# Where the weight stream keeps the low half of each split weight block

A Trainium2 kernel in Tile, reviewed for correctness before it was run.

## The reference

~~~python
import math
import jax, jax.numpy as jnp
from jax import lax
import numpy as np
D_MODEL = 1024
BATCH = 1
SEQ = 256
DEPTH = 2
HEAD_DIM = 64
ROT_DIM = HEAD_DIM // 4
ROPE_THETA = 500000.0
DIFF_HEADS = 4
DIFF_VDIM = 2 * HEAD_DIM
SB_HEADS = 8
MOBA_HEADS = 8
MOBA_BLOCK = 256
MOBA_TOPK = 3
MOBA_Q_CHUNK = 64
Q_BLOCK = 128
FFN_DIM = 2816
NORM_EPS = 1e-6
DIFF_QK_W = DIFF_HEADS * 2 * HEAD_DIM
DIFF_W = DIFF_HEADS * DIFF_VDIM
SB_W = SB_HEADS * HEAD_DIM
MOBA_W = MOBA_HEADS * HEAD_DIM
IN_SIZES = (DIFF_QK_W, DIFF_QK_W, DIFF_W, SB_W, SB_W, SB_W, MOBA_W, MOBA_W, MOBA_W, D_MODEL, D_MODEL, D_MODEL)
IN_W = 3 * (DIFF_QK_W + DIFF_QK_W // 2) + 3 * SB_W + 3 * MOBA_W - 3 * (DIFF_QK_W // 2) + 3 * D_MODEL - 3 * DIFF_QK_W + DIFF_QK_W * 2 + DIFF_W
kernel_name = "hybrid_diff_stickbreak_moba_macaron"
def rms_norm(x, gain):
    xf = x.astype(jnp.float32)
    y = xf * lax.rsqrt(jnp.mean(xf * xf, axis=-1, keepdims=True) + NORM_EPS)
    return (y * gain.astype(jnp.float32)).astype(x.dtype)
def swiglu(x, wg, wu, wd):
    return (jax.nn.silu(x @ wg) * (x @ wu)) @ wd
def rope_tables(seq_len):
    pos = jnp.arange(seq_len, dtype=jnp.float32)
    inv_freq = ROPE_THETA ** (-jnp.arange(0, ROT_DIM, 2, dtype=jnp.float32) / ROT_DIM)
    ang = pos[:, None] * inv_freq[None, :]
    return jnp.cos(ang), jnp.sin(ang)
def partial_rope(x, cos, sin):
    half = ROT_DIM // 2
    c = cos.astype(x.dtype)
    s = sin.astype(x.dtype)
    x1 = x[..., :half]
    x2 = x[..., half:ROT_DIM]
    return jnp.concatenate([x1 * c - x2 * s, x2 * c + x1 * s, x[..., ROT_DIM:]], axis=-1)
def split_heads(t, n_heads):
    b, s, _ = t.shape
    return t.reshape(b, s, n_heads, -1).transpose(0, 2, 1, 3)
def merge_heads(t):
    b, h, s, d = t.shape
    return t.transpose(0, 2, 1, 3).reshape(b, s, h * d)
def sweep_blocks(fn, n_blocks):
    out = lax.map(fn, jnp.arange(n_blocks))
    n, b, h, blk, d = out.shape
    return out.transpose(1, 2, 0, 3, 4).reshape(b, h, n * blk, d)
def diff_attention(q, k, v, lam, cos, sin):
    seq = q.shape[3]
    q = partial_rope(q, cos, sin)
    k = partial_rope(k, cos, sin)
    scale = HEAD_DIM ** -0.5
    kpos = jnp.arange(seq)
    lam = lam.astype(jnp.float32)
    def block(i):
        q0 = i * Q_BLOCK
        qb = lax.dynamic_slice_in_dim(q, q0, Q_BLOCK, axis=3)
        logits = jnp.einsum('bhmqd,bhmkd->bhmqk', qb, k).astype(jnp.float32) * scale
        qpos = q0 + jnp.arange(Q_BLOCK)
        causal = kpos[None, :] <= qpos[:, None]
        p = jax.nn.softmax(jnp.where(causal, logits, -jnp.inf), axis=-1)
        w = p[:, :, 0] - lam * p[:, :, 1]
        return jnp.einsum('bhqk,bhkd->bhqd', w.astype(v.dtype), v)
    return sweep_blocks(block, seq // Q_BLOCK)
def stick_breaking_attention(q, k, v):
    seq = q.shape[2]
    scale = HEAD_DIM ** -0.5
    kpos = jnp.arange(seq)
    def block(i):
        q0 = i * Q_BLOCK
        qb = lax.dynamic_slice_in_dim(q, q0, Q_BLOCK, axis=2)
        z = jnp.einsum('bhqd,bhkd->bhqk', qb, k).astype(jnp.float32) * scale
        qpos = q0 + jnp.arange(Q_BLOCK)
        strict = kpos[None, :] < qpos[:, None]
        log_keep = jnp.where(strict, jax.nn.log_sigmoid(-z), 0.0)
        shifted = jnp.concatenate([log_keep[..., 1:], jnp.zeros_like(log_keep[..., :1])], axis=-1)
        log_surv = lax.cumsum(shifted, axis=3, reverse=True)
        w = jnp.where(strict, jnp.exp(jax.nn.log_sigmoid(z) + log_surv), 0.0)
        return jnp.einsum('bhqk,bhkd->bhqd', w.astype(v.dtype), v)
    return sweep_blocks(block, seq // Q_BLOCK)
def moba_attention(q, k, v, cos, sin):
    b, h, seq, hd = q.shape
    q = partial_rope(q, cos, sin)
    k = partial_rope(k, cos, sin)
    nb = -(-seq // MOBA_BLOCK)
    pad = nb * MOBA_BLOCK - seq
    kp = jnp.pad(k, ((0, 0), (0, 0), (0, pad), (0, 0)))
    vp = jnp.pad(v, ((0, 0), (0, 0), (0, pad), (0, 0)))
    kblk = kp.reshape(b, h, nb, MOBA_BLOCK, hd)
    vblk = vp.reshape(b, h, nb, MOBA_BLOCK, hd)
    kmean = jnp.mean(kblk, axis=3)
    topk = min(MOBA_TOPK, nb)
    scale = hd ** -0.5
    blk_ids = jnp.arange(nb)
    gather = jax.vmap(jax.vmap(lambda a, idx: a[idx]))
    def chunk(i):
        q0 = i * MOBA_Q_CHUNK
        qb = lax.dynamic_slice_in_dim(q, q0, MOBA_Q_CHUNK, axis=2)
        qpos = q0 + jnp.arange(MOBA_Q_CHUNK)
        own = q0 // MOBA_BLOCK
        gate = jnp.einsum('bhqd,bhnd->bhqn', qb, kmean).astype(jnp.float32)
        gate = jnp.where(blk_ids < own, gate, -jnp.inf)
        _, idx = lax.top_k(gate, topk)
        ksel = gather(kblk, idx)
        vsel = gather(vblk, idx)
        past_ok = jnp.arange(topk) < own
        lp = jnp.einsum('bhqd,bhqrkd->bhqrk', qb, ksel).astype(jnp.float32) * scale
        lp = jnp.where(past_ok[:, None], lp, -jnp.inf).reshape(b, h, MOBA_Q_CHUNK, topk * MOBA_BLOCK)
        kown = lax.dynamic_slice_in_dim(kp, own * MOBA_BLOCK, MOBA_BLOCK, axis=2)
        vown = lax.dynamic_slice_in_dim(vp, own * MOBA_BLOCK, MOBA_BLOCK, axis=2)
        lo = jnp.einsum('bhqd,bhkd->bhqk', qb, kown).astype(jnp.float32) * scale
        own_pos = own * MOBA_BLOCK + jnp.arange(MOBA_BLOCK)
        lo = jnp.where(own_pos[None, :] <= qpos[:, None], lo, -jnp.inf)
        p = jax.nn.softmax(jnp.concatenate([lp, lo], axis=-1), axis=-1)
        pp = p[..., :topk * MOBA_BLOCK].reshape(b, h, MOBA_Q_CHUNK, topk, MOBA_BLOCK).astype(v.dtype)
        po = p[..., topk * MOBA_BLOCK:].astype(v.dtype)
        return (jnp.einsum('bhqrk,bhqrkd->bhqd', pp, vsel)
                + jnp.einsum('bhqk,bhkd->bhqd', po, vown))
    return sweep_blocks(chunk, seq // MOBA_Q_CHUNK)
def hybrid_mixer(h, w_in, w_diff_o, w_sb_o, w_moba_o, w_out,
                 lq1, lk1, lq2, lk2, diff_g, lambda_init, cos, sin):
    b, s, _ = h.shape
    proj = h @ w_in
    offsets = np.cumsum(IN_SIZES)[:-1].tolist()
    (dq, dk, dv, sq, sk, sv, mq, mk, mv, g_diff, g_sb, g_moba) = jnp.split(proj, offsets, axis=-1)
    dq = dq.reshape(b, s, DIFF_HEADS, 2, HEAD_DIM).transpose(0, 2, 3, 1, 4)
    dk = dk.reshape(b, s, DIFF_HEADS, 2, HEAD_DIM).transpose(0, 2, 3, 1, 4)
    lam = (jnp.exp(jnp.sum(lq1.astype(jnp.float32) * lk1.astype(jnp.float32)))
           - jnp.exp(jnp.sum(lq2.astype(jnp.float32) * lk2.astype(jnp.float32))) + lambda_init)
    a_out = diff_attention(dq, dk, split_heads(dv, DIFF_HEADS), lam, cos, sin)
    a_out = merge_heads(rms_norm(a_out, diff_g) * (1.0 - lambda_init))
    b_out = merge_heads(stick_breaking_attention(split_heads(sq, SB_HEADS),
                                                 split_heads(sk, SB_HEADS),
                                                 split_heads(sv, SB_HEADS)))
    c_out = merge_heads(moba_attention(split_heads(mq, MOBA_HEADS),
                                       split_heads(mk, MOBA_HEADS),
                                       split_heads(mv, MOBA_HEADS), cos, sin))
    merged = (jax.nn.sigmoid(g_diff) * (a_out @ w_diff_o)
              + jax.nn.sigmoid(g_sb) * (b_out @ w_sb_o)
              + jax.nn.sigmoid(g_moba) * (c_out @ w_moba_o))
    return merged @ w_out
def setup_inputs(seed: int = 0) -> dict:
    key = jax.random.key(seed)
    ks = jax.random.split(key, 24)
    f32 = jnp.float32
    def nrm(k, shape, fan_in):
        return jax.random.normal(k, shape, f32) * (fan_in ** -0.5)
    def gain(k, shape):
        return 1.0 + 0.02 * jax.random.normal(k, shape, f32)
    L, D = DEPTH, D_MODEL
    return {
        "x": jax.random.normal(ks[0], (BATCH, SEQ, D), f32),
        "w_in": nrm(ks[1], (L, D, IN_W), D),
        "w_diff_o": nrm(ks[2], (L, DIFF_W, D), DIFF_W),
        "w_sb_o": nrm(ks[3], (L, SB_W, D), SB_W),
        "w_moba_o": nrm(ks[4], (L, MOBA_W, D), MOBA_W),
        "w_out": nrm(ks[5], (L, D, D), D),
        "lam_q1": 0.1 * jax.random.normal(ks[6], (L, HEAD_DIM), f32),
        "lam_k1": 0.1 * jax.random.normal(ks[7], (L, HEAD_DIM), f32),
        "lam_q2": 0.1 * jax.random.normal(ks[8], (L, HEAD_DIM), f32),
        "lam_k2": 0.1 * jax.random.normal(ks[9], (L, HEAD_DIM), f32),
        "diff_norm_g": gain(ks[10], (L, DIFF_VDIM)),
        "ffn1_wg": nrm(ks[11], (L, D, FFN_DIM), D),
        "ffn1_wu": nrm(ks[12], (L, D, FFN_DIM), D),
        "ffn1_wd": nrm(ks[13], (L, FFN_DIM, D), FFN_DIM),
        "ffn2_wg": nrm(ks[14], (L, D, FFN_DIM), D),
        "ffn2_wu": nrm(ks[15], (L, D, FFN_DIM), D),
        "ffn2_wd": nrm(ks[16], (L, FFN_DIM, D), FFN_DIM),
        "g_ffn1_pre": gain(ks[17], (L, D)),
        "g_ffn1_post": gain(ks[18], (L, D)),
        "g_mix_pre": gain(ks[19], (L, D)),
        "g_mix_post": gain(ks[20], (L, D)),
        "g_ffn2_pre": gain(ks[21], (L, D)),
        "g_ffn2_post": gain(ks[22], (L, D)),
    }
def reference(x, w_in, w_diff_o, w_sb_o, w_moba_o, w_out, lam_q1, lam_k1, lam_q2, lam_k2,
              diff_norm_g, ffn1_wg, ffn1_wu, ffn1_wd, ffn2_wg, ffn2_wu, ffn2_wd,
              g_ffn1_pre, g_ffn1_post, g_mix_pre, g_mix_post, g_ffn2_pre, g_ffn2_post):
    cos, sin = rope_tables(x.shape[1])
    for l in range(DEPTH):
        lambda_init = 0.8 - 0.6 * math.exp(-0.3 * l)
        x = x + 0.5 * rms_norm(swiglu(rms_norm(x, g_ffn1_pre[l]), ffn1_wg[l], ffn1_wu[l], ffn1_wd[l]),
                               g_ffn1_post[l])
        mixed = hybrid_mixer(rms_norm(x, g_mix_pre[l]), w_in[l], w_diff_o[l], w_sb_o[l], w_moba_o[l],
                             w_out[l], lam_q1[l], lam_k1[l], lam_q2[l], lam_k2[l], diff_norm_g[l],
                             lambda_init, cos, sin)
        x = x + rms_norm(mixed, g_mix_post[l])
        x = x + 0.5 * rms_norm(swiglu(rms_norm(x, g_ffn2_pre[l]), ffn2_wg[l], ffn2_wu[l], ffn2_wd[l]),
                               g_ffn2_post[l])
    return x
_drawn_inputs = setup_inputs
def setup_inputs(seed=0):
    import zlib
    import numpy as np
    out = dict(_drawn_inputs(seed))
    spreads = {}
    factors = {'lam_q2': 3.227,
     'diff_norm_g': 3.524,
     'g_ffn1_post': 3.798,
     'g_mix_post': 2.82,
     'g_ffn2_pre': 4.358,
     'g_ffn2_post': 18.982}
    for name, (base, spread) in spreads.items():
        noise = np.random.default_rng([zlib.crc32(name.encode()), seed]).standard_normal(out[name].shape)
        drawn = base * np.exp(spread * noise) if base else spread * noise
        out[name] = __import__('jax').numpy.asarray(drawn.astype(out[name].dtype))
    for name, factor in factors.items():
        out[name] = (out[name] * factor).astype(out[name].dtype)
    return out
~~~

## The kernel before

This version passed the check below.

~~~python
import itertools
import math
from contextlib import ExitStack
import concourse.bass as bass
import concourse.tile as tile
from concourse import mybir
from concourse._compat import with_exitstack
F32 = mybir.dt.float32
F32R = mybir.dt.float32r
BF16 = mybir.dt.bfloat16
AF = mybir.ActivationFunctionType
ALU = mybir.AluOpType
AX = mybir.AxisListType
PSUM = bass.MemoryType.PSUM
P = 128
D = 1024
KD = D // P
SEQ = 256
NT = SEQ // P
L = 2
FF = 2816
FC = 256
NFC = FF // FC
HEADS = 8
HD = 64
ROT = 16
EPS = 1e-6
BIG = 1.0e30
BLK = 2048
FFN_BLKS = 3 * NFC
IN_CHUNKS = 15
MIX_BLKS = 2 * IN_CHUNKS + 6 + 4
LAYER_BLKS = 2 * FFN_BLKS + MIX_BLKS
HALF = BLK // 2
W_BUFS = 5
RAW_BUFS = 5
AHEAD = 4
LAG = 3
WARM = 18
SECOND_HALF = 2
CONSTANTS = 24
START = 5
SOON = 200
DMA_SUMS = ()
REST_HEADS, REST_GATE, REST_FFN = 6, 3, 4
REST_STICK, REST_STICK_EXP, REST_DIFF, REST_MOBA, REST_MAPS, REST_NORM = 9, 4, 5, 4, 4, 7
HALVES = (slice(0, D // 2), slice(D // 2, D))
C_ID, C_MS, C_MZ, C_TRI, C_ONE, C_ROPE = 0, 128, 256, 384, 512, 640
C_W = C_ROPE + NT * 2 * ROT
class Stream:
    def __init__(self, nc, wall, raw, wp, uses):
        self.nc, self.wall, self.raw, self.wp = nc, wall, raw, wp
        self.uses, self.now = uses, 0
        self.last = {k: n for n, k in enumerate(uses)}
        self.items = list(dict.fromkeys(k for k in uses if k is not None))
        self.first = {}
        for n, k in enumerate(uses):
            self.first.setdefault(k, n)
        self.ready, self.raws, self.left = {}, {}, {}
        self.ops, self.blocks, self.thirds = [], [], {}
        for k in self.items:
            if not isinstance(k, int) and "T3" in DMA_SUMS:
                self.thirds[k[1][1]] = k[1][3]
            self.ops += [(k, op) for op in self.recipe(k)]
            for blk in self.loads(k):
                self.blocks.append(blk)
        self.done = self.loaded = 0
    def loads(self, k):
        if isinstance(k, int):
            return [k]
        name, q = k
        return {"B11": [q[0]], "T1": [q[1], q[3]], "B21": [q[2]]}.get(name, [])
    def recipe(self, k):
        if isinstance(k, int):
            return [("split", k, c, (k,) if c else (), 2) for c in range(2)]
        name, (b11, b12, b21, b22) = k
        at, plus, free = {"B11": (b11, None, ()), "T1": (b11, b12, ()), "B21": (b21, None, ()),
                          "T2": (b11, b22, ()), "B22": (b22, None, ()),
                          "T3": (b12, b22, (b12, b22)), "T4": (b11, b21, (b11, b21))}[name]
        ops = [("add", at, plus, c) for c in range(2)] if plus is not None and name not in DMA_SUMS else []
        ops += [("split", at, c, free if c else (), 2) for c in range(2)]
        after = {"B11": ("T1", b11, b12), "T1": ("T2", b11, b22), "T2": ("T4", b11, b21)}.get(name)
        if after and after[0] in DMA_SUMS:
            ops += [("dma", *after[1:])]
        return ops
    def load(self, most=RAW_BUFS):
        while self.loaded < len(self.blocks) and len(self.raws) < most:
            i = self.blocks[self.loaded]
            w = self.raws[i] = self.raw.tile([P, BLK], F32, tag="raw", name=f"raw{i}")
            step = HALF if self.loaded == 0 else BLK
            for c in range(0, BLK, step):
                self.nc.sync.dma_start(w[:, c:c + step], self.wall[i, :, c:c + step])
            self.loaded += 1
            if i in self.thirds:
                self.add_by_dma(i, self.thirds[i])
    def add_by_dma(self, at, plus):
        self.nc.gpsimd.dma_start(self.raws[at], self.wall[plus], accum_op=ALU.add)
    def room(self, k):
        i = self.items.index(k, max(0, len(self.ready) - 1))
        return i < W_BUFS or self.last[self.items[i - W_BUFS]] < self.now
    def step(self):
        nc = self.nc
        k, op = self.ops[self.done]
        self.load()
        if op[0] == "dma":
            self.add_by_dma(*op[1:])
        elif op[0] == "add":
            c = slice(op[3] * HALF, (op[3] + 1) * HALF)
            nc.vector.tensor_add(self.raws[op[1]][:, c], self.raws[op[1]][:, c], self.raws[op[2]][:, c])
        else:
            _, at, n, free, of = op
            if k not in self.ready:
                self.ready[k] = [self.wp.tile([P, BLK], F32R, tag="w" + c, name=f"w{c}{len(self.ready)}")
                                 for c in ("hi", "lo")]
            c = slice(n * BLK // of, (n + 1) * BLK // of)
            hi, lo = (a[:, c] for a in self.ready[k])
            w = self.raws[at][:, c]
            nc.scalar.activation(hi, w, AF.Copy)
            nc.vector.tensor_sub(lo, w, hi.bitcast(F32))
            for f in free:
                del self.raws[f]
        self.done += 1
        self.load()
    def ahead(self, most):
        while self.done < len(self.ops) and most > 0:
            k = self.ops[self.done][0]
            if self.first[k] > self.now + AHEAD or not self.room(k):
                return
            self.step()
            most -= 1
    def get(self, k):
        while k not in self.ready or (self.done < len(self.ops) and self.ops[self.done][0] == k):
            self.step()
        return self.ready[k]
@with_exitstack
def trunk(ctx: ExitStack, tc, x, wall, gpre, gpost, lamv, dgain, cst, out):
    nc = tc.nc
    cp = ctx.enter_context(tc.tile_pool(name="const", bufs=1))
    raw = ctx.enter_context(tc.tile_pool(name="raw", bufs=RAW_BUFS))
    wp = ctx.enter_context(tc.tile_pool(name="w", bufs=W_BUFS))
    sp = ctx.enter_context(tc.tile_pool(name="act", bufs=2))
    ps = ctx.enter_context(tc.tile_pool(name="ps", bufs=2, space=PSUM))
    tr_tags = itertools.cycle(("tr", "z"))
    def tr_tile(shape, name, tag=None):
        return ps.tile(shape, F32, tag=tag or next(tr_tags), name=name, bufs=1)
    warm = cp.tile([P, 1], F32, tag="warm", name="warm")
    nc.gpsimd.memset(warm, 0.0)
    nc.scalar.activation(warm, warm, AF.Silu)
    xs = [cp.tile([P, D], F32, tag=f"x{t}", name=f"x{t}") for t in range(NT)]
    for h in (0, D // 2):
        nc.sync.dma_start(xs[0][:, h:h + D // 2], x[:P, h:h + D // 2])
    ident = cp.tile([P, P], F32, tag="ident", name="ident")
    nc.scalar.dma_start(ident, cst[:, C_ID:C_ID + P])
    zero = cp.tile([P, 512], BF16, tag="zero", name="zero")
    nc.vector.memset(zero, 0.0)
    idle = ps.tile([P, 512], F32, tag="gu", name="idle")
    for _ in range(WARM):
        nc.tensor.matmul(idle, zero[:, :P], zero, start=True, stop=True)
    gains = {}
    def gain(kind, i):
        if (kind, i) not in gains:
            src = gpre if kind == "pre" else gpost
            g = sp.tile([P, D], F32, tag="gain", name=f"g{kind}{i}", bufs=2)
            nc.sync.dma_start(g, bass.AP(tensor=src.tensor, offset=src.offset + i * D,
                                         ap=[[0, P], [1, D]]))
            gains[kind, i] = g
        return gains[kind, i]
    gain("pre", 0)
    plan = program()
    w = Stream(nc, wall, raw, wp, [k for _, k in plan if k is not None])
    w.load(1)
    nc.sync.dma_start(xs[1], x[P:, :])
    w.load(3)
    dg = cp.tile([P, L], F32, tag="dg", name="dg")
    nhalf = cp.tile([P, 4], F32, tag="nhalf", name="nhalf")
    nc.gpsimd.memset(nhalf, -0.5)
    def rstd_of(ssq, n, k, scale, name, tag="rstd"):
        r = sp.tile([P, k], F32, tag=tag, name=name, bufs=4)
        plus = EPS * scale ** -2
        for s in ssq:
            nc.gpsimd.tensor_scalar(r, s, scale ** -2 / n, plus, op0=ALU.mult, op1=ALU.add)
            plus = r
        nc.gpsimd.tensor_tensor(r, r, nhalf[:, :k], op=ALU.pow)
        return r
    def sumsq(src, n, name):
        junk = sp.tile([P, n], F32, tag="t4", name=name + "j", bufs=4)
        s = sp.tile([P, 1], F32, tag="ssq", name=name + "s", bufs=4)
        nc.scalar.activation(junk, src, AF.Square, accum_out=s)
        return s
    side, waiting = [], []
    def tick():
        for task in list(waiting):
            if next(task, side) is side:
                side.remove(task)
                waiting.remove(task)
    def rest(n):
        for _ in range(n):
            yield
    def start(task):
        next(task)
        side.append(task)
        return task
    def finish(task):
        for _ in task:
            pass
    def soon():
        return tc.high_priority(offset=SOON)
    def pair(nk, name, tag, bufs):
        if nk == 2:
            both = sp.tile([P, 2, nk, P], F32R, tag=tag, name=name, bufs=bufs)
            return [both[:, 0], both[:, 1]]
        if tag == "xT":
            return [sp.tile([P, nk, P], F32R, tag=tag + c, name=name + c, bufs=bufs) for c in "hl"]
        return [sp.tile([P, nk, P], F32R, tag=tag, name=name + c, bufs=bufs) for c in "hl"]
    def split_T(src, dst, a, n, name, keep=None):
        hi, lo = (d[:, a:a + n] for d in dst[:2])
        pt = tr_tile([P, 4, P], name, "tr" if name[0] == "f" and n == 2 else None)
        for k in range(n):
            nc.tensor.transpose(pt[:, k, :], src[:, (a + k) * P:(a + k + 1) * P], ident)
        with soon():
            nc.scalar.activation(hi, pt[:, :n], AF.Copy)
            nc.vector.tensor_sub(lo, pt[:, :n], hi.bitcast(F32))
            if keep is not None:
                nc.scalar.activation(keep[:, a:a + n], pt[:, :n], AF.Copy)
    def split_T_later(src, dst, a, n, name, ticks):
        yield from rest(ticks)
        split_T(src, dst, a, n, name)
    xg, quads = {}, {}
    def gained(t, i, c):
        if t not in xg:
            xg[t] = sp.tile([P, D], F32, tag="t4", name=f"xg{i}{t}", bufs=4)
        nc.vector.tensor_mul(xg[t][:, c], xs[t][:, c], gain("pre", i)[:, c])
    def normed(t, i):
        with soon():
            r = rstd_of([sumsq(xs[t], D, f"n{i}{t}")], D, 1, 1.0, f"n{i}{t}r", "rpre")
            xg[t] = sp.tile([P, D], F32, tag="t4", name=f"xg{i}{t}", bufs=4)
            for c in HALVES:
                nc.vector.scalar_tensor_tensor(xg[t][:, c], xs[t][:, c], r, gain("pre", i)[:, c],
                                               op0=ALU.mult, op1=ALU.mult)
    def prenorm(t, i, name, keep=False):
        src = xg.pop(t)
        if keep:
            r, quads[t] = None, sp.tile([P, KD, P], F32, tag="t4", name=name + "q", bufs=4)
        else:
            r = rstd_of([sumsq(xs[t], D, name)], D, 1, 1.0, name + "r", "rpre")
        xT = pair(KD, name + "T", "xT", NT)
        yield xT, r
        for a in (0, 4):
            split_T(src, xT, a, 4, f"{name}p{a}", quads[t] if keep else None)
            yield
    def postnorm(t, acc, i, scale, name):
        y = sp.tile([P, D], F32, tag="t4", name=name + "y", bufs=4)
        with soon():
            r = rstd_of([sumsq(acc[:, c], D // 2, name + str(n)) for n, c in enumerate(HALVES)],
                        D, 1, scale, name + "r")
        g = gain("post", i)
        for c in HALVES:
            if c.start:
                yield
            with soon():
                nc.vector.scalar_tensor_tensor(y[:, c], acc[:, c], r, g[:, c],
                                               op0=ALU.mult, op1=ALU.mult)
                nc.vector.tensor_add(xs[t][:, c], xs[t][:, c], y[:, c])
                if i + 1 == 3 * L:
                    nc.scalar.dma_start(out[t * P:(t + 1) * P, c], xs[t][:, c])
                elif (i + 1) % 3 == 1:
                    gained(t, i + 1, c)
        if i + 1 < 3 * L and (i + 1) % 3 != 1:
            normed(t, i + 1)
        yield
    def mm3(o, xT, k, wblk, kk, width, first, last, **kw):
        xh, xl = xT
        wh, wl = (b.rearrange("p (k n) -> p k n", n=width) for b in wblk)
        for n in range(0, width, 512):
            nc.tensor.matmul(o[:, n:n + 512], xh[:, k, :], wh[:, kk, n:n + 512],
                             start=first, stop=False, **kw)
            nc.tensor.matmul(o[:, n:n + 512], xh[:, k, :], wl[:, kk, n:n + 512],
                             start=False, stop=False, **kw)
        for n in range(0, width, 512):
            nc.tensor.matmul(o[:, n:n + 512], xl[:, k, :], wh[:, kk, n:n + 512],
                             start=False, stop=last, **kw)
    def block(o, left, k, first, last):
        wb = w.get(k)
        for kk in range(4):
            mm3(o, left, kk, wb, kk, 512, first and kk == 0, last and kk == 3,
                skip_group_check=True)
            if kk % 2:
                tick()
        yield
    def proj(o, xT, j, nhb):
        for hb in range(nhb):
            wb = w.get(j + hb)
            for kk in range(4):
                mm3(o, xT, 4 * hb + kk, wb, kk, 512, hb == 0 and kk == 0,
                    hb == nhb - 1 and kk == 3)
                if kk % 2:
                    tick()
            if hb < nhb - 1:
                yield
    def wide(acc, xT, k0, j, first, last):
        wb = w.get(j)
        if last:
            for c in HALVES:
                for kk in range(2):
                    wh, wl = (b.rearrange("p (k n) -> p k n", n=D)[:, kk, c] for b in wb)
                    for x, y in ((0, wh), (0, wl), (1, wh)):
                        nc.tensor.matmul(acc[:, c], xT[x][:, k0 + kk, :], y, start=False,
                                         stop=kk == 1 and x == 1)
                tick()
            return
        for kk in range(2):
            mm3(acc, xT, k0 + kk, wb, kk, D, first and kk == 0, last and kk == 1)
            tick()
    class FFN:
        def __init__(self, i, j):
            self.i, self.j, self.nm = i, j, f"f{i}"
            self.xT, self.acc, self.hs, self.o, self.c, self.begin, self.end = ({} for _ in range(7))
        def pre(self, t, a):
            if not a:
                self.begin[t] = prenorm(t, self.i, f"{self.nm}{t}", True)
                self.xT[t], _ = next(self.begin[t])
            next(self.begin[t])
            if t and a:
                self.sums()
        def sums(self):
            (a11, a12), (a21, a22) = ([quads[t][:, k:k + 4] for k in (0, 4)] for t in range(2))
            self.S = {}
            for n, o, x, op, y in (("1", a22, a21, ALU.subtract, a22), ("2", a22, a22, ALU.subtract, a11),
                                   ("3", a11, a11, ALU.subtract, a21), ("4", a12, a12, ALU.add, a22)):
                nc.vector.tensor_tensor(o, x, y, op=op)
                hi, lo = self.S[n] = pair(4, f"{self.nm}S{n}", "k2", 8)
                nc.scalar.activation(hi, o, AF.Copy)
                nc.vector.tensor_sub(lo, o, hi.bitcast(F32))
            quads.clear()
        def left(self, n):
            if n in "14":
                t = 0 if n == "1" else 1
                return [b[:, 4 * t:4 * t + 4] for b in self.xT[t]]
            if n == "2":
                return [b[:, 4:] for b in self.xT[0]]
            return self.S[{"5": "1", "6": "2", "7": "3", "3": "4"}[n]]
        def act(self, t, c, gu, h):
            with soon():
                nc.scalar.activation(h[:, :FC], gu[:, :FC], AF.Silu)
                nc.vector.tensor_mul(h[:, :FC], h[:, :FC], gu[:, FC:])
            self.hs[t, c] = pair(FC // P, f"{self.nm}{t}hT{c}", "mT", 8)
            self.hs[t, c].append(start(split_T_later(h, self.hs[t, c], 0, FC // P, f"{self.nm}{t}hp{c}",
                                                     REST_FFN)))
        def up(self, t, c, hb, k):
            if hb == 0:
                self.o[t] = ps.tile([P, 512], F32, tag="gu", name=f"{self.nm}{t}gu{c}")
            for _ in block(self.o[t], [b[:, 4 * hb:4 * hb + 4] for b in self.xT[t]], k, hb == 0, hb == 1):
                pass
            if hb:
                h = sp.tile([P, 512], F32, tag="tok", name=f"{self.nm}{t}h{c}", bufs=4)
                self.act(t, c, self.o[t], h)
        def down(self, t, c, k):
            if c == 0:
                self.acc[t] = ps.tile([P, D], F32, tag="acc", name=f"{self.nm}{t}acc")
            finish(self.hs[t, c].pop())
            wide(self.acc[t], self.hs.pop((t, c)), 0, k, c == 0, c == NFC - 1)
        def seven(self, n, c, k):
            bank = {"1": "X", "2": "X", "5": "Z", "3": "Z"}.get(n, "Y")
            nm = f"{self.nm}c{c}"
            o = self.o
            if n in "156":
                tag = "z" if bank == "Z" else "gu"
                o[bank] = ps.tile([P, 512], F32, tag=tag, name=nm + bank, bufs=1 if bank == "Z" else 2)
            for _ in block(o[bank], self.left(n), k, n in "156", True):
                pass
            o = o[bank]
            def tmp(m, tag):
                return sp.tile([P, 512], F32, tag=tag, name=nm + m, bufs=4)
            q = self.c
            with soon():
                if n == "1":
                    q["s1"] = tmp("s1", "mg")
                    nc.scalar.activation(q["s1"], o, AF.Copy)
                elif n == "5":
                    q["s15"] = tmp("s15", "mg")
                    nc.vector.tensor_sub(q["s15"], o, q["s1"])
                elif n == "2":
                    self.act(0, c, o, tmp("h11", "tok"))
                elif n == "6":
                    q["u2"] = tmp("u2", "mg")
                    nc.vector.tensor_add(q["u2"], o, q["s1"])
                elif n == "3":
                    nc.vector.tensor_sub(q["u2"], o, q["u2"])
                    self.act(0, c + 1, q["u2"], q["u2"])
                elif n == "7":
                    nc.vector.tensor_sub(q["s15"], q["s15"], o)
                    self.act(1, c + 1, q["s15"], q["s15"])
                elif n == "4":
                    nc.vector.tensor_add(q["s1"], q["s1"], o)
                    self.act(1, c, q["s1"], q["s1"])
        def post(self, t):
            if t not in self.end:
                self.end[t] = postnorm(t, self.acc[t], self.i, 0.5, f"{self.nm}{t}o")
            next(self.end[t])
    rope_t = cp.tile([P, NT * 2 * ROT], F32, tag="rope", name="rope_t")
    rope = rope_t.rearrange("p (t k r) -> p t k r", t=NT, k=2)
    mask_s = cp.tile([P, P], F32, tag="masks", name="mask_s")
    mask_z = cp.tile([P, P], F32, tag="maskz", name="mask_z")
    tri = cp.tile([P, 2, P], F32R, tag="tri", name="tri")
    lam = cp.tile([P, L], F32, tag="lam", name="lam")
    lsum = cp.tile([P, L, 2], F32, tag="lsum", name="lsum")
    def constants():
        cs = sp.tile([P, C_W], F32, tag="t4", name="cs", bufs=4)
        lv = sp.tile([P, L, 4, HD], F32, tag="tok", name="lv", bufs=4)
        for a, b in ((cs, cst), (dg, dgain), (lv, bass.AP(tensor=lamv.tensor, offset=lamv.offset,
                                                          ap=[[0, P], [1, L * 4 * HD]]))):
            tc.keep_in_program_order(nc.sync.dma_start(a, b))
        nc.vector.tensor_copy(rope_t, cs[:, C_ROPE:C_W])
        for m, c in ((mask_s, C_MS), (mask_z, C_MZ)):
            nc.vector.tensor_copy(m, cs[:, c:c + P])
        nc.vector.tensor_copy(tri, cs[:, C_TRI:C_TRI + 2 * P].rearrange("p (a b) -> p a b", a=2))
        lprod = sp.tile([P, L, 2, HD], F32, tag="tok", name="lprod", bufs=4)
        nc.vector.tensor_mul(lprod, lv[:, :, 0:4:2, :], lv[:, :, 1:4:2, :])
        nc.vector.tensor_reduce(lsum, lprod, axis=AX.X, op=ALU.add)
        nc.scalar.activation(lsum, lsum, AF.Exp)
        linit = [0.8 - 0.6 * math.exp(-0.3 * l) for l in range(L)]
        for l in range(L):
            nc.vector.scalar_tensor_tensor(lam[:, l:l + 1], lsum[:, l, 0:1], linit[l], lsum[:, l, 1:2],
                                           op0=ALU.add, op1=ALU.subtract)
            nc.vector.tensor_scalar(dg[:, l:l + 1], dg[:, l:l + 1], 1.0 - linit[l], None, op0=ALU.mult)
    kT, vS = {}, {}
    def rotate(src, t, name):
        s = src.rearrange("p (h d) -> p h d", d=HD)
        cc = rope[:, t, 0, None, :].to_broadcast([P, HEADS, ROT])
        sn = rope[:, t, 1, :]
        h = ROT // 2
        a = sp.tile([P, HEADS, ROT], F32, tag="rot", name=name + "ra", bufs=4)
        b = sp.tile([P, HEADS, ROT], F32, tag="rot", name=name + "rb", bufs=4)
        nc.vector.tensor_mul(a, s[:, :, :ROT], cc)
        nc.vector.tensor_mul(b[:, :, :h], s[:, :, h:ROT], sn[:, None, :h].to_broadcast([P, HEADS, h]))
        nc.vector.tensor_mul(b[:, :, h:], s[:, :, :h], sn[:, None, h:].to_broadcast([P, HEADS, h]))
        nc.vector.tensor_add(s[:, :, :ROT], a, b)
    def heads_T(dst, o, t, scale, rot, name, tag, bufs):
        tok = sp.tile([P, 512], F32, tag="tok", name=name + "tok", bufs=4)
        nc.scalar.activation(tok, o, AF.Copy, scale=scale)
        if rot:
            rotate(tok, t, name)
        r = sp.tile([P, 4, P], F32, tag=tag, name=name, bufs=bufs)
        dst.append(r)
        yield from rest(REST_HEADS)
        pt = tr_tile([P, 4, P], name + "p")
        for k in range(4):
            nc.tensor.transpose(pt[:, k, :], tok[:, k * P:(k + 1) * P], ident)
        nc.scalar.activation(r, pt, AF.Copy)
    def head(a, h):
        return a[(h % 2) * HD:(h % 2 + 1) * HD, h // 2, :]
    def groups(t):
        per = 8 // (t + 1)
        return [range(g * per, (g + 1) * per) for g in range(t + 1)]
    def softmax(t, mixer, qT, ms, name):
        nk, n = (t + 1) * P, len(ms) // 2
        s = ps.tile([P, 2, n, nk], F32, tag="acc", name=name + "S")
        for i, m in enumerate(ms):
            for kb in range(t + 1):
                nc.tensor.matmul(s[:, i % 2, i // 2, kb * P:(kb + 1) * P], head(qT, m),
                                 head(kT[mixer, kb], m),
                                 start=i < 2 and kb == 0, stop=True, skip_group_check=True)
        d = s[:, :, :, t * P:]
        nc.vector.tensor_add(d, d, mask_s[:, None, None, :].to_broadcast([P, 2, n, P]))
        mn = sp.tile([P, 2, n], F32, tag="mn", name=name + "m")
        nc.vector.tensor_reduce(mn, s, axis=AX.X, op=ALU.min)
        e = sp.tile([P, 2, n, nk], F32, tag="t4", name=name + "e", bufs=4)
        sm = sp.tile([P, 2, n], F32, tag="sm", name=name + "s")
        for i in range(2 * n):
            b, i = i % 2, i // 2
            nc.scalar.activation(e[:, b, i, :], s[:, b, i, :], AF.Exp, bias=mn[:, b, i:i + 1],
                                 scale=-1.0, accum_out=sm[:, b, i:i + 1])
        r = sp.tile([P, 2, n], F32, tag="rs", name=name + "r")
        nc.vector.reciprocal(r, sm)
        return e, r
    def maps_T(e, cols, t, name):
        pt = tr_tile([P, 4, P], name + "p")
        blocks = [(a, kb) for a in cols for kb in range(t + 1)]
        for n, (a, kb) in enumerate(blocks):
            nc.tensor.transpose(pt[:, n, :], e[:, a % 2, a // 2, kb * P:(kb + 1) * P], ident)
        r = sp.tile([P, 4, P], F32, tag="tok", name=name, bufs=4)
        nc.scalar.activation(r[:, :len(blocks)], pt[:, :len(blocks)], AF.Copy)
        return {b: r[:, n, :] for n, b in enumerate(blocks)}
    def diff_attention(y, t, l, qT, name):
        yield
        po = sp.tile([P, 4, P], F32, tag="tok", name=name + "o", bufs=4)
        for g, ms in enumerate(groups(t)):
            e, r = softmax(t, "a", qT, ms, f"{name}g{g}")
            yield from rest(REST_DIFF)
            n = len(ms) // 2
            lr = sp.tile([P, n], F32, tag="lr", name=f"{name}lr{g}")
            nc.vector.tensor_scalar(lr, r[:, 1, :], lam[:, l:l + 1], None, op0=ALU.mult)
            for i in range(n):
                nc.vector.tensor_scalar(e[:, 1, i, :], e[:, 1, i, :], lr[:, i:i + 1], None,
                                        op0=ALU.mult)
                nc.vector.scalar_tensor_tensor(e[:, 0, i, :], e[:, 0, i, :], r[:, 0, i:i + 1],
                                               e[:, 1, i, :], op0=ALU.mult, op1=ALU.subtract)
            yield
            wT = maps_T(e, range(0, 2 * n, 2), t, f"{name}T{g}")
            yield from rest(REST_MAPS)
            pa = tr_tile([P, n, P], f"{name}a{g}")
            for i in range(n):
                h = ms[0] // 2 + i
                for kb in range(t + 1):
                    nc.tensor.matmul(pa[:, i, :], wT[2 * i, kb], vS["a", kb][:, h * P:(h + 1) * P],
                                     start=kb == 0, stop=kb == t, skip_group_check=True)
            nc.scalar.activation(po[:, ms[0] // 2:ms[0] // 2 + n, :], pa, AF.Copy)
            yield
        sq = sp.tile([P, 4, P], F32, tag="tok", name=name + "sq", bufs=4)
        nc.scalar.activation(sq, po, AF.Square)
        ssq = sp.tile([P, 4], F32, tag="ssq4", name=name + "ssq")
        nc.vector.tensor_reduce(ssq, sq, axis=AX.X, op=ALU.add)
        rs = rstd_of([ssq], P, 4, 1.0, name + "rs")
        nc.vector.tensor_mul(po, po, rs[:, :, None].to_broadcast([P, 4, P]))
        yield from rest(REST_NORM)
        pt = tr_tile([P, 4, P], name + "at")
        for h in range(4):
            nc.tensor.transpose(pt[:, h, :], po[:, h, :], ident)
        nc.scalar.activation(y[0], pt, AF.Copy, scale=dg[:, l:l + 1])
        nc.vector.scalar_tensor_tensor(y[1], pt, dg[:, l:l + 1], y[0].bitcast(F32), op0=ALU.mult,
                                       op1=ALU.subtract)
    def moba_attention(y, t, qT, name):
        yield
        for g, ms in enumerate(groups(t)):
            e, r = softmax(t, "c", qT, ms, f"{name}g{g}")
            yield from rest(REST_MOBA)
            n = len(ms)
            for i in range(n):
                eh = e[:, i % 2, i // 2, :]
                nc.vector.tensor_scalar(eh, eh, r[:, i % 2, i // 2:i // 2 + 1], None, op0=ALU.mult)
            yield
            per = 4 // (t + 1)
            for c in range(0, n, per):
                cols = range(c, c + per)
                pT = maps_T(e, cols, t, f"{name}T{g}{c}")
                yield from rest(REST_MAPS)
                pa = tr_tile([P, per // 2, P], f"{name}a{g}{c}")
                for i in cols:
                    for kb in range(t + 1):
                        nc.tensor.matmul(head(pa, i - c), vS["c", kb][:, ms[i] * HD:(ms[i] + 1) * HD],
                                         pT[i, kb], start=kb == 0, stop=kb == t, skip_group_check=True)
                put(pa, y, ms[c:c + per])
    def put(pa, y, ms):
        c = slice(ms[0] // 2, ms[0] // 2 + len(ms) // 2)
        nc.scalar.activation(y[0][:, c, :], pa, AF.Copy)
        nc.vector.tensor_sub(y[1][:, c, :], pa, y[0][:, c, :].bitcast(F32))
    def stick_attention(y, t, qT, name):
        yield
        for g, ms in enumerate(groups(t)):
            nm = f"{name}g{g}"
            n = len(ms) // 2
            blocks = range(t + 1)
            z = ps.tile([P, 2, t + 1, n, P], F32, tag="acc", name=nm + "z")
            for kb in blocks:
                for i, h in enumerate(ms):
                    nc.tensor.matmul(z[:, i % 2, kb, i // 2, :], head(kT["b", kb], h), head(qT, h),
                                     start=i < 2 and kb == 0, stop=True, skip_group_check=True)
            d = z[:, :, t]
            nc.vector.tensor_add(d, d, mask_z[:, None, None, :].to_broadcast([P, 2, n, P]))
            a = sp.tile([P, 2, t + 1, n, P], F32, tag="t4", name=nm + "a", bufs=4)
            nc.scalar.activation(a, z, AF.Abs)
            nc.scalar.activation(a, a, AF.Exp, scale=-1.0)
            nc.scalar.activation(a, a, AF.Ln, bias=1.0)
            nc.vector.scalar_tensor_tensor(a, z, 0.0, a, op0=ALU.max, op1=ALU.add)
            sh = sp.tile([P, 2, t + 1, n, P], F32R, tag="t4", name=nm + "sh", bufs=4)
            sl = sp.tile([P, 2, t + 1, n, P], F32R, tag="t4", name=nm + "sl", bufs=4)
            nc.scalar.activation(sh, a, AF.Copy)
            nc.vector.tensor_sub(sl, a, sh.bitcast(F32))
            yield from rest(REST_STICK)
            for b in range(2):
                for kb in blocks:
                    for k2 in range(kb, t + 1):
                        for s in (sh, sl):
                            nc.tensor.matmul(z[:, b, kb], tri[:, 0 if k2 == kb else 1, :],
                                             s[:, b, k2], start=False, stop=True,
                                             skip_group_check=True)
            wt = sp.tile([P, 2, t + 1, n, P], F32, tag="t4", name=nm + "w", bufs=4)
            nc.scalar.activation(wt, z, AF.Exp)
            yield from rest(REST_STICK_EXP)
            pa = tr_tile([P, n, P], nm + "o")
            for i, h in enumerate(ms):
                for kb in blocks:
                    nc.tensor.matmul(head(pa, i), vS["b", kb][:, h * HD:(h + 1) * HD],
                                     wt[:, i % 2, kb, i // 2, :],
                                     start=kb == 0, stop=kb == t, skip_group_check=True)
            put(pa, y, ms)
            yield
    def mixer(t, l, j):
        nm = f"m{l}{t}"
        pre = prenorm(t, 3 * l + 1, nm)
        xT, r = next(pre)
        next(pre)
        yield
        next(pre)
        yield
        rq = sp.tile([P, 2], F32, tag="rq", name=nm + "rq", bufs=2)
        for i in range(2):
            nc.gpsimd.tensor_scalar(rq[:, i:i + 1], r, 0.25 * i - 0.125, None, op0=ALU.mult)
        ys, att = {}, {}
        mT = {}
        mg = [sp.tile([P, 512], F32, tag="mg", name=f"{nm}mg{n}", bufs=4) for n in range(2)]
        def gated(mx, j):
            for n in range(2):
                o = ps.tile([P, 512], F32, tag="gu", name=f"{nm}{mx}g{n}")
                yield from proj(o, xT, j, 2)
                s = sp.tile([P, 512], F32, tag="tok", name=f"{nm}{mx}s{n}", bufs=4)
                nc.scalar.activation(s, o, AF.Sigmoid, scale=r)
                yield
                o = ps.tile([P, 512], F32, tag="gu", name=f"{nm}{mx}y{n}")
                finish(att[mx])
                yield from proj(o, ys[mx], j + 2, 1)
                j += 3
                m = mg[n]
                if mx == "a":
                    nc.vector.tensor_mul(m, s, o)
                else:
                    nc.vector.tensor_mul(s, s, o)
                    nc.vector.tensor_add(m, m, s)
                if mx == "c":
                    mT[n] = pair(4, f"{nm}gT{n}", "mT", 8)
                    mT[n].append(start(split_T_later(m, mT[n], 0, 4, f"{nm}gp{n}", REST_GATE)))
                yield
        for mx in "abc":
            qk, chains = [], []
            for part in range(3):
                o = ps.tile([P, 512], F32, tag="gu", name=f"{nm}{mx}{part}")
                yield from proj(o, xT, j, 2)
                j += 2
                n = f"{nm}{mx}{'qkv'[part]}"
                rot = mx != "b"
                if part == 0:
                    chains.append(start(heads_T(qk, o, t, rq[:, :1] if rot else rq[:, 1:], rot, n, "k2", 8)))
                elif part == 1:
                    chains.append(start(heads_T(qk, o, t, r, rot, n, "k2", 8)))
                    kT[mx, t] = qk[1]
                else:
                    v = sp.tile([P, 512], F32, tag="k2", name=n, bufs=8)
                    nc.scalar.activation(v, o, AF.Copy, scale=r)
                    vS[mx, t] = v
                if part < 2:
                    yield
            for task in chains:
                finish(task)
            n = f"{nm}{mx}"
            y = ys[mx] = pair(4, n + "y", "mT", 8)
            if mx == "a":
                att[mx] = start(diff_attention(y, t, l, qk[0], n))
                yield
            elif mx == "b":
                att[mx] = start(stick_attention(y, t, qk[0], n))
                yield
                yield from gated("a", j)
                j += 6
            else:
                att[mx] = start(moba_attention(y, t, qk[0], n))
                yield
                yield from gated("b", j)
                yield from gated("c", j + 6)
                j += 12
        acc = ps.tile([P, D], F32, tag="acc", name=nm + "acc")
        for q in range(4):
            if q % 2 == 0:
                finish(mT[q // 2].pop())
            wide(acc, mT[q // 2], q % 2 * 2, j + q, q == 0, q == 3)
            if q < 3:
                yield
        yield from postnorm(t, acc, 3 * l + 1, 1.0, nm + "o")
    now = {}
    gains_of = {}
    def run(step, k):
        kind, n, t, *a = step
        l, sub = divmod(n, 3)
        if k is not None:
            waiting[:] = side
            w.ahead(4)
        else:
            waiting[:] = []
        if n not in now:
            j = l * LAYER_BLKS + (0, FFN_BLKS, FFN_BLKS + MIX_BLKS)[sub]
            now[n] = [mixer(t, l, j) for t in range(NT)] if sub == 1 else FFN(n, j)
        if sub == 1:
            next(now[n][t], None)
        else:
            getattr(now[n], kind)(t, *a, *((k,) if k is not None else ()))
        if k is not None:
            w.now += 1
    with tc.manual_schedule(engines={nc.scalar.engine, nc.vector.engine}):
        normed(0, 0)
        for _ in range(2):
            w.step()
        for n, (step, k) in enumerate(plan[:START]):
            run(step, k)
            if n == 1:
                normed(1, 0)
    for n, (step, k) in enumerate(plan[START:]):
        if n == CONSTANTS:
            constants()
        run(step, k)
def program():
    out = []
    for n in range(3 * L):
        l, sub = divmod(n, 3)
        j = l * LAYER_BLKS + (0, FFN_BLKS, FFN_BLKS + MIX_BLKS)[sub]
        steps = mixer_steps(n, j) if sub == 1 else ffn_steps(n, j)
        if n:
            i = max(i for i, (_, k) in enumerate(out) if k is not None)
            out.insert(i + 1, steps.pop(1))
            out.insert(i, steps.pop(0))
        out += steps
    return out
def mixer_steps(n, j):
    order = []
    for i in range(MIX_BLKS):
        lag = LAG if i < MIX_BLKS - 8 else LAG + 1
        order += [(i + lag - 0.5, 1, j + i), (i, 0, j + i)]
    order += [(-2, 0, None), (-1, 0, None), (LAG - 1.1, 1, None), (LAG - 0.6, 1, None)]
    order += [(MIX_BLKS - 1 + SECOND_HALF, 0, None), (MIX_BLKS + LAG + 1, 1, None)]
    return [(("mix", n, t), k) for _, t, k in sorted(order, key=lambda e: e[:2])]
def ffn_steps(n, j):
    ju = {c: j + (0 if c == 0 else 3 * c - 1) for c in range(NFC)}
    jd = {c: j + (3 * c + 4 if c < NFC - 1 else FFN_BLKS - 1) for c in range(NFC)}
    def u(t, c, hb):
        return (("up", n, t, c, hb), ju[c] + hb)
    def d(t, c):
        return (("down", n, t, c), jd[c])
    def p(c, name):
        item = {"1": "B11", "5": "T1", "2": "B21", "6": "T2", "3": "B22", "7": "T3", "4": "T4"}[name]
        return (("seven", n, name, c), (item, (ju[c], ju[c + 1], ju[c] + 1, ju[c + 1] + 1)))
    def none(kind, t, *a):
        return ((kind, n, t, *a), None)
    def seven(c, e, rest, last=()):
        r = iter(rest)
        def more():
            return [x for x in [next(r, None)] if x]
        out = [p(c, "1"), u(0, e, 0), u(0, e, 1), p(c, "5"), p(c, "2")] + more()
        out += [u(1, e, 0), u(1, e, 1), p(c, "6")] + more() + [p(c, "3")] + more()
        return out + [p(c, "7")] + more() + [*last[:1], p(c, "4"), *last[1:]]
    def two(c):
        return [d(t, e) for e in (c, c + 1) for t in range(2)]
    pre = [[none("pre", t, a) for a in range(2)] for t in range(2)]
    post = [none("post", t) for t in range(2)]
    if n:
        out = pre[0] + [u(0, 0, 0), u(0, 0, 1), p(1, "1"), pre[1][0], p(1, "2"), pre[1][1],
                        u(1, 0, 0), u(1, 0, 1), d(0, 0), p(1, "5"), u(0, 3, 0), u(0, 3, 1), p(1, "6"), p(1, "3"),
                        d(1, 0), u(1, 3, 0), u(1, 3, 1), p(1, "7"), d(0, 3), p(1, "4"), d(1, 3)]
        out += seven(4, 6, two(1), (d(0, 6), d(1, 6))) + seven(7, 9, two(4))
        out += [d(0, 7), u(0, 10, 0), u(0, 10, 1), u(1, 10, 0), u(1, 10, 1), d(0, 9), d(0, 8), d(0, 10)]
        return out + [post[0], d(1, 7), post[0], d(1, 9), d(1, 8), d(1, 10), post[1], post[1]]
    out = pre[0] + [u(0, 0, 0), *pre[1], u(1, 0, 0), u(0, 0, 1), u(1, 0, 1), u(0, 3, 0), u(1, 3, 0),
                    d(0, 0), d(1, 0), u(0, 3, 1), u(1, 3, 1)]
    out += seven(1, 6, [d(0, 3), d(1, 3)], (d(0, 6), d(1, 6))) + seven(4, 9, two(1)) + seven(7, 10, two(4))
    out += [d(0, 9), d(0, 7), d(0, 8), d(0, 10)]
    return out + [post[0], d(1, 9), post[0], d(1, 7), d(1, 8), d(1, 10), post[1], post[1]]
def _blocks(a):
    import numpy as np
    def f(n):
        return np.asarray(a[n])
    layers = []
    for l in range(L):
        def ffn(n):
            wg = f(n + "_wg")[l].reshape(KD, P, NFC, FC)
            wu = f(n + "_wu")[l].reshape(KD, P, NFC, FC)
            gu = np.stack([wg, wu], axis=3)
            gu = gu.transpose(2, 0, 1, 3, 4).reshape(NFC, 2, 4, P, 512)
            gu = gu.transpose(0, 1, 3, 2, 4).reshape(NFC, 2, P, BLK)
            wd = f(n + "_wd")[l].reshape(NFC, 2, P, D).transpose(0, 2, 1, 3).reshape(NFC, P, BLK)
            order = []
            for c in range(NFC):
                order += [gu[c, 0], gu[c, 1]]
                if c:
                    order.append(wd[c - 1])
            return order + [wd[NFC - 1]]
        win = f("w_in")[l].reshape(2, 4, P, IN_CHUNKS, 512).transpose(3, 0, 2, 1, 4)
        win = win.reshape(IN_CHUNKS, 2, P, BLK)
        def chunks(c):
            return [win[c + i, h] for i in range(3) for h in range(2)]
        def gated(i, n):
            wo = f(n)[l].reshape(4, P, 2, 512).transpose(2, 1, 0, 3).reshape(2, P, BLK)
            return [b for h in range(2) for b in (win[9 + 2 * i + h, 0], win[9 + 2 * i + h, 1], wo[h])]
        mix = chunks(0) + chunks(3) + gated(0, "w_diff_o") + chunks(6)
        mix += gated(1, "w_sb_o") + gated(2, "w_moba_o")
        wout = f("w_out")[l].reshape(4, 2, P, D).transpose(0, 2, 1, 3).reshape(4, P, BLK)
        mix += list(wout)
        layers += ffn("ffn1") + mix + ffn("ffn2")
    return np.stack(layers)
def _constants():
    import numpy as np
    i = np.arange(P)
    c = np.zeros((P, C_W), np.float32)
    c[:, C_ID:C_ID + P] = np.eye(P)
    c[:, C_MS:C_MS + P] = np.where(i[None, :] > i[:, None], BIG, 0.0)
    c[:, C_MZ:C_MZ + P] = np.where(i[:, None] >= i[None, :], -BIG, 0.0)
    c[:, C_TRI:C_TRI + P] = np.where(i[:, None] >= i[None, :], -1.0, 0.0)
    c[:, C_ONE:C_ONE + P] = -1.0
    pos = np.arange(SEQ, dtype=np.float32)
    inv = np.float32(500000.0) ** (-np.arange(0, ROT, 2, dtype=np.float32) / np.float32(ROT))
    ang = pos[:, None] * inv[None, :].astype(np.float32)
    cos, sin = np.cos(ang), np.sin(ang)
    table = np.stack([np.concatenate([cos, cos], 1), np.concatenate([-sin, sin], 1)], axis=1)
    c[:, C_ROPE:] = table.reshape(NT, P, 2 * ROT).transpose(1, 0, 2).reshape(P, -1)
    return c
def kernel(**inputs):
    import numpy as np
    import concourse.bacc as bacc
    from concourse.bass_utils import run_bass_kernel_spmd
    a = {k: np.asarray(v) for k, v in inputs.items()}
    arrays = {
        "x": a["x"].reshape(SEQ, D),
        "wall": _blocks(a),
        "gpre": np.stack([a["g_ffn1_pre"], a["g_mix_pre"], a["g_ffn2_pre"]], 1).reshape(3 * L, D),
        "gpost": np.stack([a["g_ffn1_post"], a["g_mix_post"], a["g_ffn2_post"]], 1).reshape(3 * L, D),
        "lamv": np.stack([a["lam_q1"], a["lam_k1"], a["lam_q2"], a["lam_k2"]], 1),
        "dgain": a["diff_norm_g"].T,
        "cst": _constants(),
    }
    arrays = {k + "_dram": np.ascontiguousarray(v) for k, v in arrays.items()}
    nc = bacc.Bacc("TRN2", target_bir_lowering=False, num_devices=1,
                   dynamic_dma_scratch_size=1024)
    args = [nc.dram_tensor(k, v.shape, F32, kind="ExternalInput").ap() for k, v in arrays.items()]
    o = nc.dram_tensor("out_dram", (SEQ, D), F32, kind="ExternalOutput").ap()
    with tile.TileContext(nc) as tc:
        trunk(tc, *args, o)
    r = run_bass_kernel_spmd(nc, [arrays], core_ids=[0])
    return r.results[0]["out_dram"].reshape(1, SEQ, D)
~~~

## The change

The weight stream splits every fp32 block into an F32R high half and an F32R residual for the three-product matmul. The change writes the residual back over the raw block it came from, through an F32R view. It no longer allocates a separate `wlo` tile. This drops five 8 KiB-per-partition buffers from the `w` pool and leaves the arithmetic of the split as it was.

~~~diff
--- before.py
+++ after.py
@@ -109,15 +109,15 @@
             nc.vector.tensor_add(self.raws[op[1]][:, c], self.raws[op[1]][:, c], self.raws[op[2]][:, c])
         else:
             _, at, n, free, of = op
             if k not in self.ready:
-                self.ready[k] = [self.wp.tile([P, BLK], F32R, tag="w" + c, name=f"w{c}{len(self.ready)}")
-                                 for c in ("hi", "lo")]
+                self.ready[k] = [self.wp.tile([P, BLK], F32R, tag="whi", name=f"whi{len(self.ready)}"),
+                                 self.raws[at].bitcast(F32R)]
             c = slice(n * BLK // of, (n + 1) * BLK // of)
-            hi, lo = (a[:, c] for a in self.ready[k])
+            hi = self.ready[k][0][:, c]
             w = self.raws[at][:, c]
             nc.scalar.activation(hi, w, AF.Copy)
-            nc.vector.tensor_sub(lo, w, hi.bitcast(F32))
+            nc.vector.tensor_sub(w.bitcast(F32R), w, hi.bitcast(F32))
             for f in free:
                 del self.raws[f]
         self.done += 1
         self.load()
~~~

## The check

The check is the build for the chip, then a run in the instruction-level simulator with its race detector on. The run must end, and the outputs must be finite and agree with the reference within bounds. The ways it can end:

A. it passes
B. a data race: two accesses to the same memory (SBUF, PSUM or DRAM) that nothing orders, a PSUM bank conflict among them
C. a semaphore race: a wait that different increments can meet, or an increment or clear that is not ordered with a wait and can change what the wait sees
D. deadlock or hang: instructions wait on each other for ever, whether the build finds the cycle, the simulator stops, or the run times out
E. NaN or inf turns up in an output or on the way
F. wrong values: finite, but they differ from the reference by more than the check allows
G. a read of memory that was never written or still holds another tile's data, or an access out of bounds
H. the build refuses the kernel: no space, an operand or instruction that the hardware rules do not allow, or a check of the builder such as low-precision accumulation
I. the chip stops the program with an error

## The review, before the run

**Operand forms: safe.**
- `bitcast` on a whole tile is already used (`sh.bitcast(F32)`), and `mm3` only needs `rearrange` on the result.
- `tensor_sub(w.bitcast(F32R), w, ...)` is elementwise in place at one address with equal element size.
- Matmul still sees F32R operands.

**Ordering: safe.** The view belongs to the raw tile, so Tile orders the DMA, split, add and matmul accesses. No race is visible.

**Lifetime of `raw`: the main risk.**
- Formerly a plain block's raw slot was free once both halves were split. Now the slot is held until the last matmul that reads the residual.
- `del self.raws[f]` and `len(self.raws) < most` still leave out a block once its splits and sums are done. They no longer describe the five slots (`RAW_BUFS = 5`).

**First FFN.**
- Raws arrive as 0, 1, 8, 4, 9, 2, 17, 18, 5, 6, 3, 13, 22.
- With 2, 17, 18, 5, 6 live, raw 3 waits for 17 or 18, that is for `u(1,6,·)`. Its `gu` tile follows X and `u(0,6)` and needs nothing from raw 3, so those matmuls can move ahead.
- Raw 13 then gets a slot, and 22 follows after `d(1,3)`. This sequence can proceed.
- In the manual region the traced splits need only the first five raws.

**Mixer.** With lag 3 or 4, about four blocks are live. Five slots suffice.

**FFN with n > 0 (first at n = 2).** Block numbers are relative to `j`.
- The order is `u(0,0,0), u(0,0,1), p(1,"1"), p(1,"2"), u(1,0,·), d(0,0), p(1,"5"), u(0,3,0), u(0,3,1), p(1,"6"), p(1,"3"), d(1,0), u(1,3,0)…`.
- Raw order is 0, 1, 2, 3, 4, 5, 6, 8, 9. The `whi` order is 0, 1, B11, B21, 4, T1, 8, 9, T2, B22, T3.
- Raws 0 and 1 free after `u(1,0,·)` and admit 5 and 6. Raw 4 can free if `d(1,0)` is moved forward, which admits 8.
- The five slots then hold 2, 3, 5, 6, 8, and raw 9 needs one of them:
  - Raw 2 is held until T4's matmul, and T4 follows T2.
  - Raw 3 is held until T4's add, `raws[2] += raws[3]`, which follows T2's split.
  - Raw 5 is held until `p7` reads T3's residual. T3's `whi` comes after T2's.
  - Raw 6 is held until `p3` reads B22's residual. B22's `whi` also comes after T2's.
  - Raw 8 is held until `u(1,3,0)`. Its `gu` tile follows Y, and Y's first write is `p6`, which multiplies by T2.
- T2's `whi` cannot be first written before block 9's `whi`, because tiles of one tag are first written in code order. Block 9's `whi` needs raw 9.
- All five exits therefore lead back to raw 9. Reordering ready work does not break this, and a slot cycle is found at build time.

**Values, if it were scheduled.** The Winograd sums reuse the raw tile after its split.
- B11's recipe has `free=()` because T1 later runs `tensor_add(self.raws[b11], self.raws[b11], self.raws[b12])`. Now `raws[b11]` holds only B11's residual, so T1 is about B12 instead of B11+B12.
- T2 adds B22 to T1's residual. T3 adds B22's residual to B12. T4 is the sum of two residuals.
- In the first FFN, T1's ops are traced at `now = 9`, before `p(1,"1")` at 10, so B11's own low operand is also replaced.
- These errors are of the order of the weights, finite, and far past rounding.

**Other checks.** PSUM banks and start flags are untouched. Every byte read has been written. No exponent sees a new range, so NaN is unlikely. SBUF use goes down.

The least trusted place is `self.raws[at].bitcast(F32R)` as the stored low half. It lengthens the raw lifetime beyond five slots and overwrites data that later sums need. The slot cycle comes first because it is found before the simulator runs.

Chances: A 1%, B 1%, C 0%, D 78%, E 1%, F 15%, G 1%, H 3%, I 0%.

Forecast: D

## The result

The version deadlocked.

~~~text
DeadlockException: Deadlock detected!
Tile gpost1_3550 (needed by I-3551, InstDMACopy from kernel.py::164) is waiting for a slot of tag 'gain' of pool 'act' (bufs=2); all of that tag's slots are held by gpost0_1475, gpre1_1480.
Tile raw12_678 (needed by I-679, InstDMACopy from kernel.py::92) is waiting for a slot of tag 'raw' of pool 'raw' (bufs=5); all of that tag's slots are held by raw11_597, raw14_632, raw15_634, raw26_599, raw27_606.
Tile f01gu9_870 (needed by I-871, InstMatmult from kernel.py::275) is waiting for a slot of tag 'gu' of pool 'ps' (bufs=2); all of that tag's slots are held by f00gu9_793, f0c4X_761.
If the tiles on a line above must be live at the same time, raise bufs= for their tag or give some of them another tag.
  line 821, in kernel: with tile.TileContext(nc) as tc:
~~~

## Why

**The fault.** The changed lines are `self.raws[at].bitcast(F32R)` as the stored low half and `nc.vector.tensor_sub(w.bitcast(F32R), w, hi.bitcast(F32))`. Before, a plain block's raw tile was finished once its two splits were done. Now the matmuls read the residual from it, so its slot is held until the block's last matmul. `del self.raws[f]` still drops the entry after the split, so `len(self.raws) < most` counts fewer tiles than are live.

**Code order in the first FFN, trip `seven(4, 9, two(1))`.** `ju[4]=11`, `ju[5]=14` and `ju[9]=26`, so the quad is (11, 14, 12, 15) and `u(·,9,·)` uses 26 and 27. Items are first used in the order B11, 26, 27, T1, B21. `loads` therefore asks for raws 11, 26, 27, 14, 15, 12. The sixth is the tool's waiter, and the first five are its five holders.

The steps run `p1, u(0,9,0), u(0,9,1), p5, p2, d(0,1), u(1,9,0), u(1,9,1), p6, …, p3, …, p7, …, p4`.

**Who waits for whom.**
- Raws 11, 14 and 15 serve T2, T3, T4 and B22, all later in code than B21. They were live at this point before the change too.
- Raws 26 and 27 are new holders. They are read by `u(1,9,0)` and `u(1,9,1)`, which follow `p2`.
- `u(1,9,0)` needs `f01gu9`. That tile comes after `f0c4X` and `f00gu9` in code, and they hold both `gu` slots.
- `f0c4X` ends with `p2` and its `act`. `p2` multiplies by B21, which is split from raw 12.

So raw 12 waits for raw 26 or 27, these wait for `f01gu9`, and `f01gu9` waits for `f0c4X`, which waits for raw 12. The ring closes only if `f00gu9` is stuck as well.

**Why `f00gu9` is stuck (inferred).** Trip `seven(1, 6, …)` has the same shape, with raws 2, 17, 18, 5, 6 and then 3. It got through: raw 3 comes before raw 12 in code and is no longer among the holders. A visible difference is `constants()`. With `START = 5` and `CONSTANTS = 24` it runs just before plan step 29, which is `p(4,"1")`.

By the `room` and `AHEAD` limits, block 26's split falls in plan step 26, and it triggers the load of raw 12. The constants' sync DMAs, under `tc.keep_in_program_order`, thus come after raw 12's DMA. If they stay behind it, `lv` of tag `tok` is never written. Tiles of one tag are first written in code order, so `f00h9`, a later `tok` tile, cannot be written. Then `act` cannot finish reading `f00gu9`. On this reading neither tile waits for a full set of slots, which fits the absence of a `tok` line.

**The `gain` line.** `gpost1_3550` comes far later in code, and its holders `gpost0` and `gpre1` serve postnorms after this FFN. It is a consequence.

**A second fault, which no run reached.** T1 runs `tensor_add(self.raws[op[1]]…)` on raw b11, which now holds only B11's residual. T2, T3 and T4 go wrong in the same way. The operand errors are of the size of the weights.

**Repair.** None is shown. The direct one is to restore the separate `wlo` tile with `lo` as the target of the subtraction. That is the earlier version, which passed the check. It returns the short raw lifetime and keeps the raw data for the sums. Raising `bufs=` for `raw`, as the tool suggests, could open the ring but would leave the overwritten sums (not run). The change did not touch the `gain` and `gu` buffer counts, though the two `gu` slots are part of the ring.

**Not settled:** what `keep_in_program_order` does exactly (`gpost0` and `gpre1` hold slots, so their sync DMAs, later in code, were placed ahead of raw 12's), why `f00gu9` is held beyond the inference above, and whether the review's ring in a later FFN would also close.

## On a chip

The build stops at the slot cycle, so no program reaches a chip and the deadlock harms nothing there. The code shows that the sums would be formed from residuals; that rests on the code, and no run shows it.

## The review in hindsight

The forecast D was right. The deciding step was "Now the slot is held until the last matmul that reads the residual", set against five slots and the order of first writes.

The place was wrong. For the first FFN the review wrote "Its `gu` tile follows X and `u(0,6)` and needs nothing from raw 3" and then "This sequence can proceed". That holds for the trip with c = 1, which the build did pass. It was then taken for the whole FFN, and the raw list stops at 22. The next trip, `seven(4, 9, …)`, was not traced.

There the load order 11, 26, 27, 14, 15, 12 gives the tool's holders and waiter directly. Placing `constants()` by `CONSTANTS = 24` and `START = 5` would have shown something new in that trip: program-ordered sync DMAs and two `tok` tiles ahead of `f00h9`.

The ring it built around raw 9 in the FFN with n = 2 was not reached by the build. Its remark that T1 is summed from a residual follows from the code but was not tested either.

## What to carry to other kernels

When a result is moved into its source buffer to save space, recount the live slots of that buffer's tag up to the last reader of the result, and check that any counter throttling its loads still counts live tiles. Trace every trip of a repeated schedule, not only the first: here one trip passed and the next trip of the same shape deadlocked. Check also whether later steps still need the source's old contents. In a slot report, compare the listed holders with the code's load order, and treat waiters far later in code as likely consequences.
